# Earlier loading of the first PEER query weights and keys, with new weight slots and a rebalanced row schedule for segment 0

A Trainium2 kernel in raw Bass, reviewed for correctness before it was run.

## The reference

~~~python
import jax
import jax.numpy as jnp
from jax import lax
import numpy as np
D_MODEL = 1024
BATCH = 1
SEQ = 128
DEPTH = 2
DEC_BATCH = 1
DEC_SEQ = 512
PAST_LEN = 128
GRID_W = 64
N_EVEN = (DEPTH + 1) // 2
N_ODD = DEPTH // 2
N_ATTN_LAYERS = N_EVEN
N_MOD = 6
EPS = 1e-6
CONV_WIDTH = 512
CONV_KERNEL = 31
N_HEADS = 8
N_KV_HEADS = 2
HEAD_DIM = 64
ATTN_WIDTH = N_HEADS * HEAD_DIM
KV_WIDTH = N_KV_HEADS * HEAD_DIM
Q_BLOCK = 128
ROPE_THETA = 10000.0
FOURIER_GROUPS = 4
FOURIER_GROUP_DIM = 128
FOURIER_WIDTH = FOURIER_GROUPS * FOURIER_GROUP_DIM
SHORT_WIDTH = 512
SHORT_KERNEL = 3
EVEN_IN = 2 * CONV_WIDTH + ATTN_WIDTH + 2 * KV_WIDTH
EVEN_OUT = CONV_WIDTH + ATTN_WIDTH
ODD_IN = FOURIER_WIDTH + 3 * SHORT_WIDTH
ODD_OUT = FOURIER_WIDTH + SHORT_WIDTH
PEER_HEADS = 8
PEER_KEYS = 128
PEER_EXPERTS = PEER_KEYS * PEER_KEYS
PEER_QDIM = 256
PEER_HALF = PEER_QDIM // 2
PEER_TOPK = 16
PEER_TOKEN_BLOCK = 128
kernel_name = 'hybrid_diffusion_prefix_trunk_step'
def rms_norm(x, g):
    xf = x.astype(jnp.float32)
    y = xf * lax.rsqrt(jnp.mean(xf * xf, axis=-1, keepdims=True) + EPS)
    return (y * g.astype(jnp.float32)).astype(x.dtype)
def layer_norm(x, g, b):
    xf = x.astype(jnp.float32)
    mu = jnp.mean(xf, axis=-1, keepdims=True)
    xc = xf - mu
    var = jnp.mean(xc * xc, axis=-1, keepdims=True)
    y = xc * lax.rsqrt(var + EPS) * g.astype(jnp.float32) + b.astype(jnp.float32)
    return y.astype(x.dtype)
def depthwise_conv(x, w):
    return lax.conv_general_dilated(x, w[:, None, :], window_strides=(1,), padding='SAME',
                                    dimension_numbers=('NWC', 'WIO', 'NWC'),
                                    feature_group_count=x.shape[-1])
def axial_rope_tables(n_tokens):
    rows = n_tokens // GRID_W
    row = jnp.repeat(jnp.arange(rows), GRID_W).astype(jnp.float32)
    col = jnp.tile(jnp.arange(GRID_W), rows).astype(jnp.float32)
    half = HEAD_DIM // 2
    inv = ROPE_THETA ** (-jnp.arange(0, half, 2, dtype=jnp.float32) / half)
    ang = jnp.concatenate([row[:, None] * inv, col[:, None] * inv], axis=-1)
    return jnp.cos(ang), jnp.sin(ang)
def apply_rope(x, cos, sin):
    xf = x.astype(jnp.float32).reshape(*x.shape[:-1], HEAD_DIM // 2, 2)
    x1, x2 = xf[..., 0], xf[..., 1]
    cc = cos[None, :, None, :]
    ss = sin[None, :, None, :]
    out = jnp.stack([x1 * cc - x2 * ss, x1 * ss + x2 * cc], axis=-1)
    return out.reshape(x.shape).astype(x.dtype)
def block_attention(q, k, v):
    b, tq = q.shape[0], q.shape[1]
    grp = N_HEADS // N_KV_HEADS
    nblk = tq // Q_BLOCK
    qb = jnp.moveaxis(q.reshape(b, nblk, Q_BLOCK, N_KV_HEADS, grp, HEAD_DIM), 1, 0)
    kf = k.astype(jnp.float32)
    vf = v.astype(jnp.float32)
    scale = HEAD_DIM ** -0.5
    def one_block(qblk):
        s = jnp.einsum('bqkgd,bskd->bkgqs', qblk.astype(jnp.float32), kf) * scale
        p = jax.nn.softmax(s, axis=-1)
        return jnp.einsum('bkgqs,bskd->bqkgd', p, vf).astype(q.dtype)
    o = lax.map(one_block, qb)
    return jnp.moveaxis(o, 0, 1).reshape(b, tq, ATTN_WIDTH)
def even_mixer(h, p, ctx_k, ctx_v, rope):
    b, t, _ = h.shape
    proj = h @ p['w_in']
    s1 = CONV_WIDTH
    s2 = 2 * CONV_WIDTH
    s3 = s2 + ATTN_WIDTH
    s4 = s3 + KV_WIDTH
    a_val, a_gate, q, k, v = jnp.split(proj, [s1, s2, s3, s4], axis=-1)
    a = a_val * jax.nn.sigmoid(a_gate)
    a = depthwise_conv(a, p['conv_w']) + p['conv_b']
    a = jax.nn.silu(layer_norm(a, p['ln_g'], p['ln_b']))
    q = rms_norm(q.reshape(b, t, N_HEADS, HEAD_DIM), p['q_g'])
    k = rms_norm(k.reshape(b, t, N_KV_HEADS, HEAD_DIM), p['k_g'])
    v = v.reshape(b, t, N_KV_HEADS, HEAD_DIM)
    if rope is None:
        attn = block_attention(q, k, v)
    else:
        cos, sin = rope
        q = apply_rope(q, cos, sin)
        k = apply_rope(k, cos, sin)
        attn = block_attention(q, jnp.concatenate([ctx_k, k], axis=1),
                               jnp.concatenate([ctx_v, v], axis=1))
    out = jnp.concatenate([a, attn], axis=-1) @ p['w_out']
    return out, k, v
def odd_mixer(h, p):
    b, t, _ = h.shape
    proj = h @ p['w_in']
    f, g_b, g_c, hv = jnp.split(proj, [FOURIER_WIDTH, FOURIER_WIDTH + SHORT_WIDTH,
                                       FOURIER_WIDTH + 2 * SHORT_WIDTH], axis=-1)
    ff = f.reshape(b, t, FOURIER_GROUPS, FOURIER_GROUP_DIM).astype(jnp.float32)
    ff = jnp.fft.fft2(ff, axes=(1, 3), norm='ortho').real
    ff = ff.astype(h.dtype).reshape(b, t, FOURIER_WIDTH)
    sd = g_b * depthwise_conv(g_c * hv, p['short_w'])
    return jnp.concatenate([ff, sd], axis=-1) @ p['w_out']
def peer(h, wq, keys, u_tab, v_tab):
    b, t, d = h.shape
    blocks = h.reshape(-1, PEER_TOKEN_BLOCK, d)
    keys_f = keys.astype(jnp.float32)
    def one_block(xb):
        n = xb.shape[0]
        q = (xb @ wq).reshape(n, PEER_HEADS, 2, PEER_HALF).astype(jnp.float32)
        s = jnp.einsum('nhpd,hpkd->nhpk', q, keys_f)
        sv, si = lax.top_k(s, PEER_TOPK)
        cand = sv[:, :, 0, :, None] + sv[:, :, 1, None, :]
        cidx = si[:, :, 0, :, None] * PEER_KEYS + si[:, :, 1, None, :]
        cand = cand.reshape(n, PEER_HEADS, PEER_TOPK * PEER_TOPK)
        cidx = cidx.reshape(n, PEER_HEADS, PEER_TOPK * PEER_TOPK)
        fv, fi = lax.top_k(cand, PEER_TOPK)
        eidx = jnp.take_along_axis(cidx, fi, axis=-1)
        gate = jax.nn.softmax(fv, axis=-1)
        ue = jnp.take(u_tab, eidx, axis=0)
        act = jax.nn.gelu(jnp.einsum('nhkd,nd->nhk', ue, xb).astype(jnp.float32))
        ve = jnp.take(v_tab, eidx, axis=0)
        return jnp.einsum('nhk,nhkd->nd', (gate * act).astype(xb.dtype), ve)
    return lax.map(one_block, blocks).reshape(b, t, d)
def modulate(x, g, shift, scale):
    return rms_norm(x, g) * (1 + scale) + shift
def setup_inputs(seed: int = 0) -> dict:
    key = jax.random.key(seed)
    ks = jax.random.split(key, 32)
    f32 = jnp.float32
    def nrm(k, shape, scale):
        return jax.random.normal(k, shape, f32) * scale
    def gain(k, shape):
        return 1.0 + 0.01 * jax.random.normal(k, shape, f32)
    cache_shape = (DEC_BATCH, N_ATTN_LAYERS, PAST_LEN, N_KV_HEADS, HEAD_DIM)
    return {
        'x_prompt': nrm(ks[0], (BATCH, SEQ, D_MODEL), 1.0),
        'x_sample': nrm(ks[1], (DEC_BATCH, DEC_SEQ, D_MODEL), 1.0),
        'cache_k': nrm(ks[2], cache_shape, 1.0),
        'cache_v': nrm(ks[3], cache_shape, 1.0),
        'c': nrm(ks[4], (DEC_BATCH, D_MODEL), 1.0),
        'c_ctx': nrm(ks[5], (D_MODEL,), 1.0),
        'w_mod': nrm(ks[6], (DEPTH, D_MODEL, N_MOD * D_MODEL), 0.5 * D_MODEL ** -0.5),
        'b_mod': nrm(ks[7], (DEPTH, N_MOD * D_MODEL), 0.01),
        'norm_mix_g': gain(ks[8], (DEPTH, D_MODEL)),
        'norm_ffn_g': gain(ks[9], (DEPTH, D_MODEL)),
        'w_in_even': nrm(ks[10], (N_EVEN, D_MODEL, EVEN_IN), D_MODEL ** -0.5),
        'w_out_even': nrm(ks[11], (N_EVEN, EVEN_OUT, D_MODEL), EVEN_OUT ** -0.5),
        'conv_dw_w': nrm(ks[12], (N_EVEN, CONV_KERNEL, CONV_WIDTH), CONV_KERNEL ** -0.5),
        'conv_dw_b': nrm(ks[13], (N_EVEN, CONV_WIDTH), 0.01),
        'conv_ln_g': gain(ks[14], (N_EVEN, CONV_WIDTH)),
        'conv_ln_b': nrm(ks[15], (N_EVEN, CONV_WIDTH), 0.01),
        'q_norm_g': gain(ks[16], (N_EVEN, HEAD_DIM)),
        'k_norm_g': gain(ks[17], (N_EVEN, HEAD_DIM)),
        'w_in_odd': nrm(ks[18], (N_ODD, D_MODEL, ODD_IN), D_MODEL ** -0.5),
        'w_out_odd': nrm(ks[19], (N_ODD, ODD_OUT, D_MODEL), ODD_OUT ** -0.5),
        'short_conv_w': nrm(ks[20], (N_ODD, SHORT_KERNEL, SHORT_WIDTH), SHORT_KERNEL ** -0.5),
        'peer_wq': nrm(ks[21], (DEPTH, D_MODEL, PEER_HEADS * PEER_QDIM), D_MODEL ** -0.5),
        'peer_keys': nrm(ks[22], (DEPTH, PEER_HEADS, 2, PEER_KEYS, PEER_HALF), PEER_HALF ** -0.5),
        'peer_u': nrm(ks[23], (DEPTH, PEER_EXPERTS, D_MODEL), D_MODEL ** -0.5),
        'peer_v': nrm(ks[24], (DEPTH, PEER_EXPERTS, D_MODEL), 0.5),
        'final_norm_g': gain(ks[25], (D_MODEL,)),
    }
def reference(x_prompt, x_sample, cache_k, cache_v, c, c_ctx, w_mod, b_mod, norm_mix_g, norm_ffn_g,
              w_in_even, w_out_even, conv_dw_w, conv_dw_b, conv_ln_g, conv_ln_b, q_norm_g, k_norm_g,
              w_in_odd, w_out_odd, short_conv_w, peer_wq, peer_keys, peer_u, peer_v, final_norm_g):
    rope = axial_rope_tables(x_sample.shape[1])
    def modulation(l, cond):
        m = jax.nn.silu(cond) @ w_mod[l] + b_mod[l]
        return m.reshape(cond.shape[0], 1, N_MOD, D_MODEL)
    xc = x_prompt
    xs = x_sample
    new_k = []
    new_v = []
    for l in range(DEPTH):
        mc = modulation(l, c_ctx[None, :])
        ms = modulation(l, c)
        hc = modulate(xc, norm_mix_g[l], mc[:, :, 0], mc[:, :, 1])
        hs = modulate(xs, norm_mix_g[l], ms[:, :, 0], ms[:, :, 1])
        if l % 2 == 0:
            j = l // 2
            p = {'w_in': w_in_even[j], 'w_out': w_out_even[j], 'conv_w': conv_dw_w[j],
                 'conv_b': conv_dw_b[j], 'ln_g': conv_ln_g[j], 'ln_b': conv_ln_b[j],
                 'q_g': q_norm_g[j], 'k_g': k_norm_g[j]}
            oc, kc, vc = even_mixer(hc, p, None, None, None)
            new_k.append(kc)
            new_v.append(vc)
            o_s, _, _ = even_mixer(hs, p, cache_k[:, j], cache_v[:, j], rope)
        else:
            j = l // 2
            p = {'w_in': w_in_odd[j], 'w_out': w_out_odd[j], 'short_w': short_conv_w[j]}
            oc = odd_mixer(hc, p)
            o_s = odd_mixer(hs, p)
        xc = xc + mc[:, :, 2] * oc
        xs = xs + ms[:, :, 2] * o_s
        hc = modulate(xc, norm_ffn_g[l], mc[:, :, 3], mc[:, :, 4])
        hs = modulate(xs, norm_ffn_g[l], ms[:, :, 3], ms[:, :, 4])
        xc = xc + mc[:, :, 5] * peer(hc, peer_wq[l], peer_keys[l], peer_u[l], peer_v[l])
        xs = xs + ms[:, :, 5] * peer(hs, peer_wq[l], peer_keys[l], peer_u[l], peer_v[l])
    y_prompt = rms_norm(xc, final_norm_g)
    y_sample = rms_norm(xs, final_norm_g)
    new_cache_k = jnp.stack(new_k, axis=1)
    new_cache_v = jnp.stack(new_v, axis=1)
    return (y_prompt, y_sample, new_cache_k, new_cache_v)
_drawn_inputs = setup_inputs
def setup_inputs(seed=0):
    import zlib
    import numpy as np
    out = dict(_drawn_inputs(seed))
    spreads = {}
    factors = {'cache_k': 5.205,
     'cache_v': 4.702,
     'norm_mix_g': 5.815,
     'norm_ffn_g': 26.031,
     'conv_dw_b': 7.739,
     'conv_ln_g': 97.827,
     'conv_ln_b': 87.942,
     'q_norm_g': 8.0,
     'k_norm_g': 5.77,
     'final_norm_g': 171.949}
    for name, (base, spread) in spreads.items():
        noise = np.random.default_rng([zlib.crc32(name.encode()), seed]).standard_normal(out[name].shape)
        drawn = base * np.exp(spread * noise) if base else spread * noise
        out[name] = jnp.asarray(drawn.astype(out[name].dtype))
    for name, factor in factors.items():
        out[name] = (out[name] * factor).astype(out[name].dtype)
    return out
~~~

## The kernel before

This version passed the check below.

Parts that the change does not touch are left out, as marked.

~~~python
from contextlib import ExitStack
import numpy as np
import concourse.bass as bass
from concourse import mybir
F32 = mybir.dt.float32
U32 = mybir.dt.uint32
ALU = mybir.AluOpType
ACT = mybir.ActivationFunctionType
AX = mybir.AxisListType.X
P = 128
D = 1024
DC = D // P
HEADS = 8
TOPK = 16
KEYS = 128
EXPERTS = KEYS * KEYS
EPS = 1e-6
NU = 8
NV = 8
NW = 3
NWA = 9
WC = 256
QUARTER = P // 4
V_LAG = 8
LATE = 4
WEIGH = 6
DIAG_AT = (10, 13, 0, 4)
GROUPS = TOPK // 4
NEG = -3.0e38
CONVK = 31
CW_ROWS = CONVK + 3
PAD = CONVK // 2
HD = 64
QK = 640
BOX = 1024
BOXES = 2
CTX, SMP = 0, 1
BLOCKS = {CTX: [0], SMP: [1, 2, 3, 4]}
PARTS = {CTX: ((0, 1),), SMP: ((0, 1), (1, 4))}
MOD_SLICES = ((0, 8), (8, 24))
FIRST_ORDER = ([("wmod", s) for s in range(8)] + [("win", 0), ("win", 2), ("wmod", 8), ("win", 1), ("win", 3), ("wmod", 9),
               ("wmod", 10), ("win", 4), ("win", 5), ("win", 6)] + [("wmod", s) for s in range(11, 24)])
BESIDE_HEAD = ((13, 14), (15, 16), (17, 18), (19, 20), (21, 22), (23,), (), ())
RATES = {(0, SMP): {"norm": 1, "vg": 5, "vg_end": 2, "qkv": 5, "attend": (3, 3, 3, 3), "conv_norm": (4, 4), "out": (1, 2),
                    "norm2": (1, 1), "slice": (2, 4)},
         (1, CTX): {"norm": 2, "f": 1, "cv": 2, "Y": 1, "ff": 1, "out": (1,), "norm2": (2,), "slice": (4,)},
         (1, SMP): {"start": 12, "norm": 1, "f": 2, "f_end": 4, "cv": 4, "cv_end": 4, "Y": 1, "ff": 1, "out": (1, 2),
                    "norm2": (1, 1), "slice": (2, 4)}}
MOD_RATE = 2
LAST_HEAD = 4
CTX_EARLY = 14
ODD_STEPS = (("fT", 0), ("fT", 1), ("cv", 0), ("cv", 1), ("fT", 2), ("fT", 3),
             ("gb", 0), ("gb", 1), ("cv", 2), ("cv", 3), ("gb", 2), ("gb", 3))
ODD_SLICES = ((0, ("fT", 1)), (4, ("cv", 1)), (6, ("cv", 1)), (1, ("fT", 3)),
              (2, ("gb", 1)), (5, ("cv", 3)), (7, ("cv", 3)), (3, ("gb", 3)))
ROWS = HEADS * TOPK
def behind(seg, r):
    if r >= TOPK + V_LAG:
        return seg, r - TOPK - V_LAG
    if isinstance(seg, int) and seg == 0:
        return None
    return seg - 1, r + ROWS - TOPK - V_LAG
def plan_boxes():
    keys = []
    def mod(l, part):
        if part == 0:
# ... lines 67 to 69 left out
    def mix(l, g):
        nb = len(BLOCKS[g])
        if l == 1:
            keys.append(("cwT", l, g))
# ... lines 74 to 125 left out
def plan_weights():
    order = []
    def mod(l, part):
        for s in range(*MOD_SLICES[part]):
            order.append((("wmod", l, s), None, 1))
    def last_use(s, g):
        return ("vg", g, 1 if s in (0, 2) else 3) if s < 4 else ("qkv", g, len(BLOCKS[g]) - 1)
    def mix(l, g):
        if (l, g) == (0, CTX):
            for kind, s in FIRST_ORDER:
                order.append((("wmod", 0, s), None, 1) if kind == "wmod" else (("win", 0, CTX, s), last_use(s, CTX), 1))
        elif l == 0:
            for s in (0, 2, 1, 3, 4, 5, 6):
                order.append((("win", l, g, s), last_use(s, g), 1))
        else:
            for s, (name, c) in ODD_SLICES:
                order.append((("win", l, g, s), (name, g, c), 1))
        for q, (lo, hi) in enumerate(PARTS[g]):
            for s in range(4):
                order.append((("wout", l, g, q, s), ("out", l, g, s, hi - 1), 1))
            for s in range(8):
                order.append((("wq", l, g, q, s), ("q", l, g, q, 2 * s + 1), 2))
    mix(0, CTX)
    mix(0, SMP)
    mod(1, 0)
    mod(1, 1)
    mix(1, CTX)
    mix(1, SMP)
    plan, counts, user = {}, [0] * NWA, [None] * NWA
    early = len(FIRST_ORDER) + 4
    for n, entry in enumerate(order):
        key, last, dmas = entry
        slot = n % NWA if n < early else (n - early) % NW
        counts[slot] += 16 * dmas
        plan[key] = (slot, counts[slot], user[slot])
        user[slot] = entry
    return plan
def build(nc, T, outs):
    boxes = plan_boxes()
    weights = plan_weights()
    y_prompt, y_sample, new_k, new_v = outs
    with ExitStack() as ctx:
        def sb(name, shape, dt=F32):
            return ctx.enter_context(nc.sbuf_tensor(name, shape, dt))
        def sem(name):
            return ctx.enter_context(nc.semaphore(name))
        def dram(name, shape):
            return nc.dram_tensor(name, shape, F32, kind="Internal").ap()
        modrow = dram("modrow", [2, 2, 6, D])
        xa = dram("xa", [10, P, D])
        xb = dram("xb", [5, P, D])
        hs = dram("hs", [10, P, D])
        sc = dram("sc", [80, P, 2, KEYS])
        ident = sb("ident", [P, P])
# ... lines 180 to 215 left out
        XM = sb("XM", [P, 4, D])
        HT = sb("HT", [P, 4096])
        CAT = sb("CAT", [P, 4096])
        BC = sb("BC", [P, 3, D])
        AR = sb("AR", [P, 7300])
        st = sb("st", [P, 64])
        ps_v = ctx.enter_context(nc.psum_tensor("ps_v", [P, D], F32))
        ps_box = [ctx.enter_context(nc.psum_tensor(f"ps_box{i}", [P, BOX], F32)) for i in range(BOXES)]
        h_cur = ctx.enter_context(nc.psum_tensor("h_cur", [P, D], F32))
# ... lines 225 to 253 left out
        named = {}
        def S(*key):
            name = "_".join(str(k) for k in key)
            if name not in named:
# ... lines 258 to 321 left out
        def index(n):
            return n if isinstance(n, int) else n.value()
        def fill(pe, key):
            box, use = boxes[key]
            if use:
                pe.wait_ge(box_free[box], use)
            return ps_box[box]
        def filled(ins, key):
            ins.then_inc(box_ready[boxes[key][0]], 1)
        def take(eng, key):
            box, use = boxes[key]
            eng.wait_ge(box_ready[box], use + 1)
            return ps_box[box]
        def give(ins, key):
            ins.then_inc(box_free[boxes[key][0]], 1)
        def given(eng, key):
            box, use = boxes[key]
            eng.wait_ge(box_free[box], use + 1)
        def slot_view(slot):
            if slot < NW:
                home = w_slots[:, slot, 0:DC * WC]
            elif slot < NW + 4:
                home = v_ring[:, 2 * (slot - NW):2 * (slot - NW) + 2, :].rearrange("p n d -> p (n d)")
            else:
                home = seg_bufs[:, 2 * (slot - NW - 4):2 * (slot - NW - 4) + 2, :].rearrange("p n d -> p (n d)")
            return home.rearrange("p (c n) -> p c n", c=DC)
        def weight(pe, key):
            slot, count, _ = weights[key]
            pe.wait_ge(w_landed[slot], count)
            return slot_view(slot)
        def weight_keys(key):
            return w_slots[:, weights[key][0], DC * WC:DC * WC + 2 * P].rearrange("p (j d) -> p j d", j=2)
        def load_weight(sp, key, src, col, extra=None):
            slot, _, before = weights[key]
            if before is not None and before[0][0] == "wmod":
                sp.wait_ge(S("wmod_read", before[0][1]), before[0][2] + 1)
            elif before is not None:
                box, use = boxes[before[1]]
                sp.wait_ge(box_ready[box], use + 1)
            sp.dma_start(slot_view(slot), src.rearrange("(c p) n -> p c n", p=P)[:, :, col:col + WC]).then_inc(w_landed[slot], 16)
            if extra is not None:
                sp.dma_start(weight_keys(key), extra).then_inc(w_landed[slot], 16)
        def tokens(g):
            return P * len(BLOCKS[g])
        def ht(g):
            return HT[:, 0:8 * tokens(g)].rearrange("p (c t) -> p c t", c=8)
        def cat(b):
# ... lines 369 to 382 left out
        Q_AT, K_AT, V_AT, MU_AT, RS_AT, CW_AT = 2168, 4216, 5496, 6136, 6648, 7160
# ... lines 384 to 404 left out
        def apart(l, g, q):
            return l == 0 and q == 0
        def h2_tile(l, g, b):
            return CAT[:, D:2 * D] if apart(l, g, 0 if b < PARTS[g][0][1] else 1) else XM[:, b, :]
        def small(b):
# ... lines 410 to 472 left out
        def _(sp):
# ... lines 474 to 481 left out
            def mod(l, part):
                for s in range(*MOD_SLICES[part]):
                    load_weight(sp, ("wmod", l, s), T["w_mod"][l], s * WC)
            def rows_out(l, part, first, end):
                for j in range(2):
                    at = P * 4 * (first - MOD_SLICES[part][0] // 4)
# ... lines 488 to 490 left out
            def mod_out(l, part):
# ... lines 492 to 495 left out
                sp.wait_ge(S("mod_out", l), 32 * (part + 1))
            def load_bc(l, g, m, slot, name):
                sp.dma_start(BC[:, slot, :], modrow[l, g, m].partition_broadcast(P)).then_inc(S(name, l, g), 16)
            def mix_in(l, g):
                bc_in(l, g)
# ... lines 501 to 504 left out
            def x_in(l, g):
                for b in range(len(BLOCKS[g])):
                    if l == 1:
                        src = xb[BLOCKS[g][b]]
# ... lines 509 to 513 left out
            def even_in(g):
                for s in (0, 2, 1, 3, 4, 5, 6):
                    load_weight(sp, ("win", 0, g, s), T["w_in_even"][0], s * WC)
                    if s == 3:
                        box, use = boxes[("hT", 0, g, 3)]
                        sp.wait_ge(box_ready[box], use + 1)
                        sp.dma_start(raw[:, 512:640], T["cache_k"][0, 0].rearrange("t v d -> t (v d)")).then_inc(S("cache_in"), 16)
                        sp.dma_start(v_t[:, 0, :], T["cache_v"][0, 0].rearrange("t v d -> t (v d)")).then_inc(S("cache_in"), 16)
            def kv_out():
                sp.wait_ge(S("rot", CTX), 1)
                sp.dma_start(new_k[0, 0].rearrange("t v d -> t (v d)"), rot[:, 512:640]).then_inc(S("kv_out"), 16)
                sp.dma_start(new_v[0, 0].rearrange("t v d -> t (v d)"), v_t[:, 0, :]).then_inc(S("kv_out"), 16)
            def odd_in(g):
                for s, _ in ODD_SLICES:
                    load_weight(sp, ("win", 1, g, s), T["w_in_odd"][0], s * WC)
                box, use = boxes[("gb", g, 3)]
                sp.wait_ge(box_ready[box], use + 1)
                sp.dma_start(dft_t(g), T["dft_ctx" if g == CTX else "dft_smp"]).then_inc(S("dft_in", g), 16)
            def wout_in(l, g, q):
                for s in range(4):
                    load_weight(sp, ("wout", l, g, q, s), T["w_out_even" if l == 0 else "w_out_odd"][0], s * WC)
            def out_in(l, g, q):
                if q == 0:
                    sp.wait_ge(S("h_tok", l, g), len(BLOCKS[g]))
                    load_bc(l, g, 2, 2, "bc_gate")
                    load_bc(l, g, 4, 0, "bc_ffn")
                    load_bc(l, g, 3, 1, "bc_ffn")
                wout_in(l, g, q)
                out_end(l, g, q)
            def out_end(l, g, q):
                lo, hi = PARTS[g][q]
                sp.wait_ge(S("x_mixed", l, g), q + 1)
                for b in range(lo, hi):
                    sp.dma_start(xa[seg_of(l, g, b)], XM[:, b, :]).then_inc(S("xa_out", l, g), 16)
            def prep(l, g, q):
                lo, hi = PARTS[g][q]
                for s in range(8):
                    load_weight(sp, ("wq", l, g, q, s), T["peer_wq"][l], s * WC,
                                extra=T["peer_keys"][l].rearrange("h j k d -> k (h j) d")[:, 2 * s:2 * s + 2, :])
                    if s == 1:
                        for b in range(lo, hi):
                            sp.wait_ge(S("h2_tok", l, g), b + 1)
                            sp.dma_start(hs[seg_of(l, g, b)], h2_tile(l, g, b)).then_inc(S("hs_out", l, g), 16)
                        sp.wait_ge(S("hs_out", l, g), 16 * hi)
                        sp.wait_ge(S("xa_out", l, g), 16 * hi)
                        if (l, g) == (0, CTX):
                            load_h(0)
                            load_seg(0, 0, CTX)
                        elif g == SMP:
                            load_h(5 * l + 1 + q)
            def final_in():
                box, use = boxes[("q", 1, SMP, 0, 15)]
                sp.wait_ge(box_ready[box], use + 1)
                sp.dma_start(final_g, T["final_norm_g"].partition_broadcast(P)).then_inc(fg_landed, 16)
            def prep_end(l, g, q):
                for h in (6, 7):
                    stored(sp, l, g, q, h)
            def load_h(seg):
                wait(sp, h_ready, seg)
                sp.dma_start(h_next[:, :], hs[index(seg)]).then_inc(h_landed, 16)
            def load_seg(seg, l, g):
                sp.dma_start(x_seg[:, :], xa[index(seg)]).then_inc(seg_landed, 16)
                sp.dma_start(g_seg[:, :], modrow[l, g, 5].partition_broadcast(P)).then_inc(seg_landed, 16)
            def store_seg(seg, l):
# ... lines 578 to 585 left out
            def segment(seg, l, g, l_before):
                load_h(seg + 1)
                store_seg(seg - 1, l_before)
                load_seg(seg, l, g)
            mod_in(0)
            for n, (kind, s) in enumerate(FIRST_ORDER):
                if kind == "wmod":
                    load_weight(sp, ("wmod", 0, s), T["w_mod"][0], s * WC)
                else:
                    load_weight(sp, ("win", 0, CTX, s), T["w_in_even"][0], s * WC)
                if (kind, s) == ("wmod", 2):
                    x_in(0, CTX)
                elif (kind, s) == ("wmod", 7):
                    tables_load()
                elif (kind, s) == ("wmod", 20):
                    kv_out()
                    sp.wait_ge(S("mod_taken", 0), 12)
                    rows_out(0, 1, 2, 3)
            sp.wait_ge(S("mod_out", 0), 32)
            load_bc(0, CTX, 2, 2, "bc_gate")
            wout_in(0, CTX, 0)
            sp.wait_ge(S("mod_taken", 0), 24)
            sp.wait_ge(S("mod_row", 0), 8)
            rows_out(0, 1, 3, 6)
            rows_out(0, 0, 0, 2)
            sp.wait_ge(S("kv_out"), 32)
            sp.wait_ge(S("mod_out", 0), 96)
            load_bc(0, CTX, 4, 0, "bc_ffn")
            load_bc(0, CTX, 3, 1, "bc_ffn")
            out_end(0, CTX, 0)
            prep(0, CTX, 0)
            mix_in(0, SMP)
            prep_end(0, CTX, 0)
            even_in(SMP)
            out_in(0, SMP, 0)
            prep(0, SMP, 0)
            store_seg(0, 0)
            load_seg(1, 0, SMP)
            out_in(0, SMP, 1)
            prep(0, SMP, 1)
            prep_end(0, SMP, 1)
            store_seg(1, 0)
            load_seg(2, 0, SMP)
            mod_in(1)
            mod_rows_in(sp, 1, (0, 1))
            for part in range(2):
                mod(1, part)
            for part in range(2):
                mod_out(1, part)
            load_h(3)
            segment(3, 0, SMP, 0)
            mix_in(1, CTX)
            store_seg(3, 0)
            load_seg(4, 0, SMP)
            odd_in(CTX)
            out_in(1, CTX, 0)
            prep(1, CTX, 0)
            load_h(5)
            prep_end(1, CTX, 0)
            store_seg(4, 0)
            load_seg(5, 1, CTX)
            mix_in(1, SMP)
            odd_in(SMP)
# ... lines 649 to 661 left out
        def _(pool):
# ... lines 663 to 666 left out
            def gather_u(i, h, k):
                wait(pool, dots_done, 16 * i + k - NU + 1)
                pool.indirect_dma_start(out=u_ring[:, k % NU, :], out_offset=None, in_=u_rows,
                                        in_offset=bass.IndirectOffsetOnAxis(ap=idx[:, h % 2, k:k + 1], axis=0)
                                        ).then_inc(u_landed[k % NU], 16)
            def gather_v(i, h, k):
                if k == 0:
                    wait(pool, idx_v_done, i + 1)
                if k % 4 == 0:
                    wait(pool, vsum_done, GROUPS * i + k // 4 - 1)
                pool.indirect_dma_start(out=v_ring[:, k % NV, :], out_offset=None, in_=v_rows,
                                        in_offset=bass.IndirectOffsetOnAxis(ap=idx_v[:, h % 2, k:k + 1], axis=0)
                                        ).then_inc(v_landed[k % NV], 16)
            def step(seg, h, first=False):
                i = seg * 8 + h
                wait(pool, topk_done, i + 1)
                for c in range(GROUPS):
                    for k in range(4 * c, 4 * c + 4):
                        gather_u(i, h, k)
                    for k in range(4 * c, 4 * c + 4):
                        if k < V_LAG and not first and not (isinstance(i, int) and i == 1):
                            gather_v(i - 2, h - 2, k + V_LAG)
                        elif k >= V_LAG and not first:
                            gather_v(i - 1, h - 1, k - V_LAG)
            for i in range(16):
                step(i // 8, i % 8, first=i == 0)
            with Segments(pool, 2, 4, per_seg) as seg:
                for h in range(HEADS):
                    step(seg, h)
            for i in range(32, 56):
                step(i // 8, i % 8)
            with Segments(pool, 7, 9, per_seg) as seg:
                for h in range(HEADS):
                    step(seg, h)
            for h in range(HEADS):
                step(9, h)
            for k in range(V_LAG, TOPK):
                gather_v(78, 6, k)
            for k in range(TOPK):
                gather_v(79, 7, k)
        @block.tensor
        def _(pe):
# ... lines 709 to 811 left out
            def even_qkv(g, beside=lambda: None):
# ... lines 813 to 829 left out
                for b in range(nb):
# ... lines 831 to 840 left out
                    filled(last, ("qkT", g, b))
            def attend(g, b, beside=lambda h: None, cut=lambda h: None):
                nk = n_keys(g)
                q, k = q_t(g), k_t(g)
# ... lines 845 to 875 left out
                filled(last, ("oT", g, b))
            def conv_norm(g, q):
                lo, hi = PARTS[g][q]
                t = P * (hi - lo)
# ... lines 880 to 923 left out
            def mix_out(l, g, q):
# ... lines 925 to 931 left out
                for s in range(4):
                    w = weight(pe, ("wout", l, g, q, s))
                    for b in range(lo, hi):
                        box = fill(pe, ("out", l, g, s, b))
                        for c in range(8):
                            last = nc.tensor.matmul(box[:, 0:WC], cat(b)[:, c, :], w[:, c, :],
                                                    start=(c == 0), stop=(c == 7))
                        filled(last, ("out", l, g, s, b))
                        rows(rate(l, g, "out", q))
            def scores(l, g, q, first=0, end=8):
                lo, hi = PARTS[g][q]
                t = P * (hi - lo)
                given(pe, ("h2T", l, g, hi - 1))
                for s in range(first, end):
                    w = weight(pe, ("wq", l, g, q, s))
                    kr = weight_keys(("wq", l, g, q, s))
                    box = fill(pe, ("kyT", l, g, q, s))
                    for j in range(2):
                        last = nc.tensor.transpose(box[:, j * P:(j + 1) * P], kr[:, j, :], ident[:, :])
                    filled(last, ("kyT", l, g, q, s))
                    for j in range(2):
                        box = fill(pe, ("q", l, g, q, 2 * s + j))
                        filled(proj_t(box[:, 0:t], w, j * P, h2_t(g, q)), ("q", l, g, q, 2 * s + j))
                        rows(rate(l, g, "slice", q) // 2)
                    given(pe, ("kyT", l, g, q, s))
                    for j in range(2):
                        n = 2 * s + j
                        given(pe, ("q", l, g, q, n))
                        box = fill(pe, ("sc", l, g, q, n))
                        for b in range(hi - lo):
                            last = nc.tensor.matmul(box[:, b * P:(b + 1) * P], q_sb(g, q, j)[:, b * P:(b + 1) * P],
                                                    ky_sb(g, q)[:, j, :], start=True, stop=True)
                        filled(last, ("sc", l, g, q, n))
            def slices(which):
                for s in which:
                    mod_slices(0, None, s, s + 1)
            cond(0)
            slices(range(6))
            turn_h(0, CTX, "hT", "h_tok")
            slices((6, 7))
            mod_turn()
            cw_turn(0, CTX)
            even_a(CTX, lambda c: slices(((), (8,), (), (9, 10))[c]))
            even_qkv(CTX, lambda: slices((11, 12)))
            attend(CTX, 0, lambda h: slices(BESIDE_HEAD[h]))
            conv_norm(CTX, 0)
            mix_out(0, CTX, 0)
            turn_h(0, CTX, "h2T", "h2_tok", 0)
            scores(0, CTX, 0, 0, 2)
            start(0)
            scores(0, CTX, 0, 2, 8)
            rows(TOPK)
            turn_h(0, SMP, "hT", "h_tok")
            even_a(SMP)
            even_qkv(SMP)
            attend(SMP, 0)
            conv_norm(SMP, 0)
            mix_out(0, SMP, 0)
            turn_h(0, SMP, "h2T", "h2_tok", 0)
            scores(0, SMP, 0)
            attend(SMP, 1, cut=next_segment)
            attend(SMP, 2)
            attend(SMP, 3)
            conv_norm(SMP, 1)
            mix_out(0, SMP, 1)
            turn_h(0, SMP, "h2T", "h2_tok", 1)
            scores(0, SMP, 1)
            rows(ROWS - place[1])
# ... lines 1000 to 1002 left out
            for part in range(2):
                mod_slices(1, fill(pe, ("mod", 1, part)), *MOD_SLICES[part])
                pe.wait_ge(S("mod_taken", 1), MOD_SLICES[part][1])
                pe.sem_inc(box_ready[boxes[("mod", 1, part)][0]], 1)
                pe.sem_inc(box_free[boxes[("mod", 1, part)][0]], 1)
            rows(ROWS - place[1])
            start(3)
# ... lines 1010 to 1044 left out
        def _(act):
# ... lines 1046 to 1140 left out
            def cw_sb(l, g):
                rows = CW_ROWS if l == 0 else 3
                box = take(act, ("cwT", l, g))
                dst = cw if l == 0 else cw_odd
                act.wait_ge(S("xm_in", l, g), 16 * len(BLOCKS[g]))
                give(nc.scalar.activation(dst, box[:, 0:4 * rows].rearrange("p (c r) -> p c r", c=4), ACT.Copy), ("cwT", l, g))
            def norm(l, g, name, q=None):
                lo, hi = (0, len(BLOCKS[g])) if q is None else PARTS[g][q]
                at = 0 if name == "hT" else 12
# ... lines 1150 to 1154 left out
                for b in range(lo, hi):
                    if name == "hT" and b >= 2:
                        box, use = boxes[("hT", l, g, b - 2)]
                        act.wait_ge(box_ready[box], use + 1)
                    junk = h_tile(b) if q is None else CAT[:, b * D:(b + 1) * D]
                    chain(nc.scalar.activation(junk, XM[:, b, :], ACT.Square, accum_out=st[:, at + b:at + b + 1]))
# ... lines 1161 to 1192 left out
            def even_qkv(g):
# ... lines 1194 to 1197 left out
                for b in range(len(BLOCKS[g])):
# ... lines 1199 to 1210 left out
                    give(nc.scalar.activation(k_t(g)[:, :, (b + off) * P:(b + off + 1) * P],
                                              box[:, 512:768].rearrange("p (v t) -> p v t", v=2), ACT.Copy), ("qkT", g, b))
            def attend(g, b, cut=lambda h: None):
                nk = n_keys(g)
                for h in range(HEADS):
# ... lines 1216 to 1218 left out
                    if n:
                        bx, use = boxes[("PT", g, (n - 1) // 8, (n - 1) % 8)]
                        act.wait_ge(box_ready[bx], use + 1)
                    give(nc.scalar.activation(prob[:, 0:nk], box[:, 0:nk], ACT.Exp, bias=st[:, 46 + n % 2:47 + n % 2],
                                              scale=HD ** -0.5, accum_out=st[:, 52 + n % 4:53 + n % 4]), ("S", g, b, h))
                    box = take(act, ("PT", g, b, h))
                    if n:
                        bx, use = boxes[("O", g, (n - 1) // 8, (n - 1) % 8)]
                        act.wait_ge(box_ready[bx], use + 1)
                    give(nc.scalar.activation(prob_t[:, 0:nk // P, :], box[:, 0:nk].rearrange("p (b n) -> p b n", n=P), ACT.Copy),
                         ("PT", g, b, h))
# ... lines 1230 to 1232 left out
                give(nc.scalar.activation(cat(b)[:, 4:8, :], box[:, 0:512].rearrange("p (c t) -> p c t", c=4), ACT.Copy),
                     ("oT", g, b))
            def conv_norm(g, q):
                lo, hi = PARTS[g][q]
                t = P * (hi - lo)
# ... lines 1238 to 1270 left out
            def mix_out(l, g, q):
                lo, hi = PARTS[g][q]
                rows(rate(l, g, "out", q) * 4 * (hi - lo))
            def scores(l, g, q, first=0, end=8):
                lo, hi = PARTS[g][q]
                t = P * (hi - lo)
                if first == 0 and (g, q) == (SMP, 0):
                    act.wait_ge(S("hs_out", l, g), 16)
                for s in range(first, end):
                    box = take(act, ("kyT", l, g, q, s))
# ... lines 1281 to 1314 left out
                scores(l, g, 0, 3, 4)
                stored(act, l, g, 0, 3)
            cond(0)
            small_in()
            norm(0, CTX, "hT")
            cw_sb(0, CTX)
            even_a(CTX)
            even_qkv(CTX)
            attend(CTX, 0)
            conv_norm(CTX, 0)
            norm(0, CTX, "h2T", 0)
            enter(0, 0, CTX)
            take_h(0)
            start(0)
            third(0, 0, CTX)
            scores(0, CTX, 0, 4, 8)
            rows(TOPK)
            all_stored(0, CTX, 0)
            norm(0, SMP, "hT")
            even_a(SMP)
            even_qkv(SMP)
            attend(SMP, 0)
            conv_norm(SMP, 0)
            mix_out(0, SMP, 0)
            norm(0, SMP, "h2T", 0)
            scores(0, SMP, 0)
            all_stored(0, SMP, 0)
            attend(SMP, 1, cut=next_segment)
            attend(SMP, 2)
            attend(SMP, 3)
            conv_norm(SMP, 1)
            mix_out(0, SMP, 1)
            norm(0, SMP, "h2T", 1)
            scores(0, SMP, 1)
            all_stored(0, SMP, 1)
# ... lines 1350 to 1395 left out
        def _(dve):
# ... lines 1397 to 1461 left out
            def seg_end(seg, l):
                wait(dve, vsum_done, 32 * seg + 32, "end")
                wait(dve, seg_landed, 32 * seg + 32)
                nc.vector.tensor_tensor(t_seg[:, :], ps_v[:, :], g_seg[:, :], ALU.mult).then_inc(acc_free, 1)
# ... lines 1466 to 1529 left out
            def unit_rows():
                dve.wait_ge(S("rms", "hT", 0, CTX), 1)
                chain(nc.vector.reciprocal(st[:, 8:9], st[:, 4:5]))
                nc.vector.tensor_scalar(h_tile(0), XM[:, 0, :], st[:, 8:9], None, ALU.mult).then_inc(S("h_tok", 0, CTX), 1)
            def norm(l, g, name, q=None):
                lo, hi = (0, len(BLOCKS[g])) if q is None else PARTS[g][q]
                at = 0 if name == "hT" else 12
                if q is None:
                    dve.wait_ge(S("bc_in", l, g), 32)
                else:
                    dve.wait_ge(S("bc_ffn", l, g), 32)
                    if not apart(l, g, q):
                        dve.wait_ge(S("xa_out", l, g), 16 * hi)
                for b in range(lo, hi):
                    dve.wait_ge(S("rms", name, l, g), b + 1)
# ... lines 1545 to 1547 left out
                    chain(nc.vector.scalar_tensor_tensor(dst, XM[:, b, :], r, BC[:, 0, :], ALU.mult, ALU.mult))
                    nc.vector.tensor_tensor(dst, dst, BC[:, 1, :], ALU.add).then_inc(S("h_tok" if name == "hT" else "h2_tok", l, g), 1)
                    rows(rate(l, g, "norm") if q is None else rate(l, g, "norm2", q))
            def even_a(g, beside=lambda c: None):
# ... lines 1552 to 1569 left out
            def even_qkv(g):
                dve.wait_ge(S("gain_in", CTX), 160)
                dve.wait_ge(tables_in, 48)
                if g == SMP:
                    dve.wait_ge(S("cache_in"), 32)
                    dup(raw[:, 512:640], g).then_inc(S("cache_dup"), 1)
                    box, use = boxes[("ckT", g)]
                    dve.wait_ge(box_ready[box], use + 1)
                for b in range(len(BLOCKS[g])):
                    given(dve, ("qkv", g, b))
# ... lines 1580 to 1585 left out
                    if b:
                        box, use = boxes[("qkT", g, b - 1)]
                        dve.wait_ge(box_ready[box], use + 1)
                    if g == CTX:
                        chain(nc.vector.tensor_tensor(rot, nrm, gain, ALU.mult))
# ... lines 1591 to 1601 left out
            def conv(g, q, lo, hi):
# ... lines 1603 to 1605 left out
                if lo == 0 and q == 0:
                    given(dve, ("vg", g, 3))
                    given(dve, ("cwT", 0, CTX))
                    if g == SMP:
                        box, use = boxes[("qkv", g, len(BLOCKS[g]) - 1)]
                        dve.wait_ge(box_ready[box], use + 1)
                for j in range(lo, hi):
                    for c in range(4):
# ... lines 1614 to 1621 left out
                        ins.then_inc(S("conv", g), 1)
            def attend(g, b, q, taps, beside=lambda h: None, cut=lambda h: None):
                nk = n_keys(g)
                def row_max(h):
# ... lines 1626 to 1631 left out
                for h in range(HEADS):
# ... lines 1633 to 1643 left out
                    if h == 0 and b:
                        bx, use = boxes[("oT", g, b - 1)]
                        dve.wait_ge(box_ready[bx], use + 1)
                    give(nc.vector.tensor_scalar(o_tok[:, h * HD:(h + 1) * HD], box[:, 0:HD], st[:, 56 + n % 4:57 + n % 4], None,
                                                 ALU.mult), ("O", g, b, h))
                    beside(h)
            def conv_norm(g, q):
                lo, hi = PARTS[g][q]
                t = P * (hi - lo)
# ... lines 1653 to 1683 left out
            def others(n):
                rows(n)
            def scores(l, g, q, first=0, end=8):
                rows(rate(l, g, "slice", q) // 2 * 2 * (end - first))
            def mix_out(l, g, q):
# ... lines 1689 to 1691 left out
                for s in range(4):
                    for b in range(lo, hi):
                        box = take(dve, ("out", l, g, s, b))
                        tmp = small(n)[:, 0:WC]
                        give(nc.vector.tensor_tensor(tmp, box[:, 0:WC], BC[:, 2, s * WC:(s + 1) * WC], ALU.mult), ("out", l, g, s, b))
                        given(dve, ("out", l, g, s, b))
                        x = XM[:, b, s * WC:(s + 1) * WC]
                        last = nc.vector.tensor_tensor(x, x, tmp, ALU.add)
                        n += 1
# ... lines 1701 to 1704 left out
                rows(rate(l, g, "out", q))
            slices(range(5))
            unit_rows()
            slices((5, 6, 7))
            even_a(CTX, lambda c: slices(((), (8,), (), (9, 10))[c]))
            conv(CTX, 0, 0, CTX_EARLY)
            even_qkv(CTX)
            slices((11, 12))
            attend(CTX, 0, 0, (CTX_EARLY, CONVK), lambda h: slices(BESIDE_HEAD[h]))
            conv_norm(CTX, 0)
            mix_out(0, CTX, 0)
            norm(0, CTX, "h2T", 0)
            topk(0, 0)
            topk(0, 1)
            start(0)
            rows(TOPK)
            norm(0, SMP, "hT")
            even_a(SMP)
            even_qkv(SMP)
            attend(SMP, 0, 0, (0, CONVK))
            conv_norm(SMP, 0)
            mix_out(0, SMP, 0)
            norm(0, SMP, "h2T", 0)
            scores(0, SMP, 0)
            attend(SMP, 1, 1, (0, 10), cut=next_segment)
            attend(SMP, 2, 1, (10, 20))
            attend(SMP, 3, 1, (20, CONVK))
            conv_norm(SMP, 1)
            mix_out(0, SMP, 1)
            norm(0, SMP, "h2T", 1)
            scores(0, SMP, 1)
            rows(ROWS - place[1])
# ... lines 1737 to 1744 left out
            rows(TOPK + V_LAG + 2)
            norm(1, CTX, "hT")
            odd_a(CTX)
            others(rate(1, CTX, "Y") + 4 * rate(1, CTX, "ff"))
# ... lines 1749 to 1779 left out
_INS = ["x_prompt", "x_sample", "cache_k", "cache_v", "c", "c_ctx", "w_mod", "b_mod", "norm_mix_g", "norm_ffn_g",
        "w_in_even", "w_out_even", "conv_dw_w", "conv_dw_b", "conv_ln_g", "conv_ln_b", "q_norm_g", "k_norm_g",
        "w_in_odd", "w_out_odd", "short_conv_w", "peer_wq", "peer_keys", "peer_u", "peer_v", "final_norm_g"]
_OUTS = [(1, P, D), (1, 4 * P, D), (1, 1, P, 2, HD), (1, 1, P, 2, HD)]
def shape_tables():
# ... lines 1785 to 1788 left out
    out = {"ident": np.eye(P), "dft_ch": np.concatenate([c, s], 1), "iota16": np.tile(np.arange(16.0), (P, 1))}
# ... lines 1790 to 1803 left out
def kernel(**inputs):
# ... lines 1805 to 1811 left out
    for name, a in list(given.items()) + list(shape_tables().items()):
        arrays[f"in_{name}_dram"] = a
        args[name] = nc.dram_tensor(f"in_{name}_dram", a.shape, _mybir.dt.from_np(a.dtype), kind="ExternalInput").ap()
    outs = [nc.dram_tensor(f"out_{i}_dram", shape, _mybir.dt.float32, kind="ExternalOutput").ap()
# ... lines 1816 to 1820 left out
~~~

## The change

The change brings the first context block's PEER inputs on chip sooner. All of layer 0's keys arrive in one transfer into the second half of `seg_bufs`. The eight query-weight slices are spread over seven slots, borrowing the `v_ring` homes, so that most of them land during the mixer instead of three at a time. `load_seg(0)`, the first V gathers and the weight plan move to suit, and eight more rows of segment 0 run before the sample mixer, with the later rates lowered to balance.

~~~diff
--- before.py
+++ after.py
@@ -37,18 +37,20 @@
 CTX, SMP = 0, 1
 BLOCKS = {CTX: [0], SMP: [1, 2, 3, 4]}
 PARTS = {CTX: ((0, 1),), SMP: ((0, 1), (1, 4))}
 MOD_SLICES = ((0, 8), (8, 24))
+WQ_SLOTS = (0, 1, 2, 3, 4, 5, 6, 0)
 FIRST_ORDER = ([("wmod", s) for s in range(8)] + [("win", 0), ("win", 2), ("wmod", 8), ("win", 1), ("win", 3), ("wmod", 9),
                ("wmod", 10), ("win", 4), ("win", 5), ("win", 6)] + [("wmod", s) for s in range(11, 24)])
 BESIDE_HEAD = ((13, 14), (15, 16), (17, 18), (19, 20), (21, 22), (23,), (), ())
-RATES = {(0, SMP): {"norm": 1, "vg": 5, "vg_end": 2, "qkv": 5, "attend": (3, 3, 3, 3), "conv_norm": (4, 4), "out": (1, 2),
+RATES = {(0, SMP): {"norm": 1, "vg": 4, "vg_end": 2, "qkv": 5, "attend": (3, 3, 3, 3), "conv_norm": (2, 4), "out": (1, 2),
                     "norm2": (1, 1), "slice": (2, 4)},
          (1, CTX): {"norm": 2, "f": 1, "cv": 2, "Y": 1, "ff": 1, "out": (1,), "norm2": (2,), "slice": (4,)},
          (1, SMP): {"start": 12, "norm": 1, "f": 2, "f_end": 4, "cv": 4, "cv_end": 4, "Y": 1, "ff": 1, "out": (1, 2),
                     "norm2": (1, 1), "slice": (2, 4)}}
 MOD_RATE = 2
 LAST_HEAD = 4
+EARLY_ROWS = 8
 CTX_EARLY = 14
 ODD_STEPS = (("fT", 0), ("fT", 1), ("cv", 0), ("cv", 1), ("fT", 2), ("fT", 3),
              ("gb", 0), ("gb", 1), ("cv", 2), ("cv", 3), ("gb", 2), ("gb", 3))
 ODD_SLICES = ((0, ("fT", 1)), (4, ("cv", 1)), (6, ("cv", 1)), (1, ("fT", 3)),
@@ -143,20 +145,25 @@
         for q, (lo, hi) in enumerate(PARTS[g]):
             for s in range(4):
                 order.append((("wout", l, g, q, s), ("out", l, g, s, hi - 1), 1))
             for s in range(8):
-                order.append((("wq", l, g, q, s), ("q", l, g, q, 2 * s + 1), 2))
+                order.append((("wq", l, g, q, s), ("q", l, g, q, 2 * s + 1), 1 if (l, g) == (0, CTX) else 2))
     mix(0, CTX)
     mix(0, SMP)
     mod(1, 0)
     mod(1, 1)
     mix(1, CTX)
     mix(1, SMP)
     plan, counts, user = {}, [0] * NWA, [None] * NWA
-    early = len(FIRST_ORDER) + 4
+    first = len(FIRST_ORDER) + 4
     for n, entry in enumerate(order):
         key, last, dmas = entry
-        slot = n % NWA if n < early else (n - early) % NW
+        if n < first:
+            slot = n % NWA
+        elif n < first + 8:
+            slot = WQ_SLOTS[n - first]
+        else:
+            slot = (n - first - 8) % NW
         counts[slot] += 16 * dmas
         plan[key] = (slot, counts[slot], user[slot])
         user[slot] = entry
     return plan
@@ -349,8 +356,11 @@
             slot, count, _ = weights[key]
             pe.wait_ge(w_landed[slot], count)
             return slot_view(slot)
         def weight_keys(key):
+            if key[1:3] == (0, CTX):
+                at = 2 * P * key[4]
+                return seg_bufs[:, 2:4, :].rearrange("p n d -> p (n d)")[:, at:at + 2 * P].rearrange("p (j d) -> p j d", j=2)
             return w_slots[:, weights[key][0], DC * WC:DC * WC + 2 * P].rearrange("p (j d) -> p j d", j=2)
         def load_weight(sp, key, src, col, extra=None):
             slot, _, before = weights[key]
             if before is not None and before[0][0] == "wmod":
@@ -531,8 +541,11 @@
                 sp.dma_start(dft_t(g), T["dft_ctx" if g == CTX else "dft_smp"]).then_inc(S("dft_in", g), 16)
             def wout_in(l, g, q):
                 for s in range(4):
                     load_weight(sp, ("wout", l, g, q, s), T["w_out_even" if l == 0 else "w_out_odd"][0], s * WC)
+            def wq_first(first, end):
+                for s in range(first, end):
+                    load_weight(sp, ("wq", 0, CTX, 0, s), T["peer_wq"][0], s * WC)
             def out_in(l, g, q):
                 if q == 0:
                     sp.wait_ge(S("h_tok", l, g), len(BLOCKS[g]))
                     load_bc(l, g, 2, 2, "bc_gate")
@@ -555,12 +568,9 @@
                             sp.wait_ge(S("h2_tok", l, g), b + 1)
                             sp.dma_start(hs[seg_of(l, g, b)], h2_tile(l, g, b)).then_inc(S("hs_out", l, g), 16)
                         sp.wait_ge(S("hs_out", l, g), 16 * hi)
                         sp.wait_ge(S("xa_out", l, g), 16 * hi)
-                        if (l, g) == (0, CTX):
-                            load_h(0)
-                            load_seg(0, 0, CTX)
-                        elif g == SMP:
+                        if g == SMP:
                             load_h(5 * l + 1 + q)
             def final_in():
                 box, use = boxes[("q", 1, SMP, 0, 15)]
                 sp.wait_ge(box_ready[box], use + 1)
@@ -603,20 +613,32 @@
                     rows_out(0, 1, 2, 3)
             sp.wait_ge(S("mod_out", 0), 32)
             load_bc(0, CTX, 2, 2, "bc_gate")
             wout_in(0, CTX, 0)
+            sp.dma_start(seg_bufs[:, 2:4, :].rearrange("p n d -> p (n d)").rearrange("p (j d) -> p j d", d=P),
+                         T["peer_keys"][0].rearrange("h j k d -> k (h j) d")).then_inc(S("keys_in"), 16)
             sp.wait_ge(S("mod_taken", 0), 24)
             sp.wait_ge(S("mod_row", 0), 8)
             rows_out(0, 1, 3, 6)
             rows_out(0, 0, 0, 2)
+            wq_first(0, 4)
             sp.wait_ge(S("kv_out"), 32)
             sp.wait_ge(S("mod_out", 0), 96)
             load_bc(0, CTX, 4, 0, "bc_ffn")
             load_bc(0, CTX, 3, 1, "bc_ffn")
+            wq_first(4, 7)
             out_end(0, CTX, 0)
-            prep(0, CTX, 0)
+            sp.wait_ge(S("h2_tok", 0, CTX), 1)
+            sp.dma_start(hs[0], h2_tile(0, CTX, 0)).then_inc(S("hs_out", 0, CTX), 16)
+            wq_first(7, 8)
+            sp.wait_ge(S("hs_out", 0, CTX), 16)
+            sp.wait_ge(S("xa_out", 0, CTX), 16)
+            load_h(0)
             mix_in(0, SMP)
             prep_end(0, CTX, 0)
+            box, use = boxes[("kyT", 0, CTX, 0, 7)]
+            sp.wait_ge(box_ready[box], use + 1)
+            load_seg(0, 0, CTX)
             even_in(SMP)
             out_in(0, SMP, 0)
             prep(0, SMP, 0)
             store_seg(0, 0)
@@ -687,10 +709,13 @@
                         if k < V_LAG and not first and not (isinstance(i, int) and i == 1):
                             gather_v(i - 2, h - 2, k + V_LAG)
                         elif k >= V_LAG and not first:
                             gather_v(i - 1, h - 1, k - V_LAG)
-            for i in range(16):
-                step(i // 8, i % 8, first=i == 0)
+            step(0, 0, first=True)
+            box, use = boxes[("q", 0, CTX, 0, 13)]
+            pool.wait_ge(box_ready[box], use + 1)
+            for i in range(1, 16):
+                step(i // 8, i % 8)
             with Segments(pool, 2, 4, per_seg) as seg:
                 for h in range(HEADS):
                     step(seg, h)
             for i in range(32, 56):
@@ -943,8 +968,10 @@
                 t = P * (hi - lo)
                 given(pe, ("h2T", l, g, hi - 1))
                 for s in range(first, end):
                     w = weight(pe, ("wq", l, g, q, s))
+                    if (l, g) == (0, CTX):
+                        pe.wait_ge(S("keys_in"), 16)
                     kr = weight_keys(("wq", l, g, q, s))
                     box = fill(pe, ("kyT", l, g, q, s))
                     for j in range(2):
                         last = nc.tensor.transpose(box[:, j * P:(j + 1) * P], kr[:, j, :], ident[:, :])
@@ -979,9 +1006,9 @@
             turn_h(0, CTX, "h2T", "h2_tok", 0)
             scores(0, CTX, 0, 0, 2)
             start(0)
             scores(0, CTX, 0, 2, 8)
-            rows(TOPK)
+            rows(TOPK + EARLY_ROWS)
             turn_h(0, SMP, "hT", "h_tok")
             even_a(SMP)
             even_qkv(SMP)
             attend(SMP, 0)
@@ -1326,10 +1353,11 @@
             enter(0, 0, CTX)
             take_h(0)
             start(0)
             third(0, 0, CTX)
+            rows(TOPK)
             scores(0, CTX, 0, 4, 8)
-            rows(TOPK)
+            rows(EARLY_ROWS)
             all_stored(0, CTX, 0)
             norm(0, SMP, "hT")
             even_a(SMP)
             even_qkv(SMP)
@@ -1716,9 +1744,9 @@
             norm(0, CTX, "h2T", 0)
             topk(0, 0)
             topk(0, 1)
             start(0)
-            rows(TOPK)
+            rows(TOPK + EARLY_ROWS)
             norm(0, SMP, "hT")
             even_a(SMP)
             even_qkv(SMP)
             attend(SMP, 0, 0, (0, CONVK))
~~~

## The check

The check is the build for the chip, then a run in the instruction-level simulator with its race detector on. The run must end, and the outputs must be finite and agree with the reference within bounds. The ways it can end:

A. it passes
B. a data race: two accesses to the same memory (SBUF, PSUM or DRAM) that nothing orders, a PSUM bank conflict among them
C. a semaphore race: a wait that different increments can meet, or an increment or clear that is not ordered with a wait and can change what the wait sees
D. deadlock or hang: instructions wait on each other for ever, whether the build finds the cycle, the simulator stops, or the run times out
E. NaN or inf turns up in an output or on the way
F. wrong values: finite, but they differ from the reference by more than the check allows
G. a read of memory that was never written or still holds another tile's data, or an access out of bounds
H. the build refuses the kernel: no space, an operand or instruction that the hardware rules do not allow, or a check of the builder such as low-precision accumulation
I. the chip stops the program with an error

## The review, before the run

**Slot arithmetic.** `FIRST_ORDER` has 31 entries, so `first` is 35. The four `wout` slices are n = 31..34 and take slots 4, 5, 6 and 7. `slot_view` puts slot 7 at `seg_bufs[:, 0:2]` and slot 8 at `seg_bufs[:, 2:4]`. Slot 8 is used at n = 8, 17 and 26. Entries 18..30 are wmod 11..23, so n = 26 is wmod 19.

**Keys into `seg_bufs[:, 2:4, :]` (least trusted).** The new `sp.dma_start(seg_bufs[:, 2:4, :]...)` overwrites slot 8 but does not go through `load_weight`, so no wait is derived from the slot's last user. Freeing wmod 19 needs `wmod_read` at 20 or more.

The waits SP has passed by then are these:
- wmod 20..23 reuse slots 0..3, last held by wmod 11..14, so they wait for 12..15.
- `wout` 0..3 reuse the slots of wmod 15..18, so they wait for 16..19.
- `mod_taken` has been waited on only to 12, and `mod_out` to 32.
- `load_bc` waits on nothing.

The strongest guarantee is therefore 19, one slice short. The wait that would cover it, `sp.wait_ge(S("mod_taken", 0), 24)`, stands on the line after the DMA.

On PE, `BESIDE_HEAD` places slices 17 and 18 beside head 2 and slices 19 and 20 beside head 3. When slice 18 releases SP, PE still has attention work to do before it reads slot 8. The 1 MiB key transfer can run into that read.

Nothing orders the write after the read. PE's `w_landed[8]` wait covers only the old load, and `keys_in` is waited on only later, in `scores`. SP also never waits for wmod 19's own landing, and the Trainium skill's DMA page says that sharing a queue does not order two DMAs' writes. If the overwrite won, slice 19 (the last quarter of the FFN scale row, m = 4) would be computed from keys.

**Query-weight slots: safe.** wq 0..3 wait for wmod 20..23 through `wmod_read` 21..24. wq 4..6 wait for `out` 0..2. wq 7 reuses slot 0 after `q` 1. Each context wq now has one DMA, matching the count `1 if (l, g) == (0, CTX) else 2`. Sample weights restart at slot 0 behind wq 7's `q` 15.

**V gathers against wq 3..6: safe.** The first `gather_v` comes in step 1. Pool first waits for `("q", 0, CTX, 0, 13)`, the last product of slice 6, so PE has finished with slots 3..6.

**Key view: safe.** `key[4]` is s, and 2·128·s plus 256 ends at 2048. The source gives [128, 16, 128], matching the destination. PE waits for `keys_in` at 16, and the single DMA adds 16.

**`load_seg(0)`: safe.** It now waits for `kyT` 7, so the last key transposes are complete. Its consumer, `seg_end`, still waits for `seg_landed` 32. `load_h(0)` follows `h2_tok`, which comes after `wout` 3 is read. The offset of `h_next` inside `seg_bufs` is not shown, but the change puts `load_seg` and not `load_h` behind `kyT` 7, which fits `h_next` lying outside 2:4.

**Deadlock: none found.** ACT now does `rows(TOPK)` before scores 4..8. The same rows on DVE need head 0's U gathers, which Pool issues before its new wait. `behind` returns None for the first 24 rows of segment 0, so no V sum is needed from PE. Pool's wait for `q` 13 needs ACT's scores, which come after those 16 rows and before head 1's rows. The three engines agree on 24 early rows.

**BC and XM reuse.** `mix_in(0, SMP)` follows explicit waits on `h2_tok`, `hs_out` and `xa_out`, so it looks sound.

**Rates.** They change only the interleaving; the remainder is still drained by `rows(ROWS - place[1])`.

Chances: A 8%, B 80%, C 1%, D 4%, E 1%, F 4%, G 1%, H 1%, I 0%.

Forecast: B

## The result

The version failed with a data race.

~~~text
RaceCondition: Single-core race (core 0)
WRITE(seg_bufs) without proper synchronization with prior op WRITE(seg_bufs) that updates w_landed8 to 48, but this WRITE only waited on w_landed8 >= 32. The prior op is SDMA packets on HWDGE queue of SP (qSPDynamicHW) engines 0,1,2,3,4,5,6,7,8,9,10,11,12,13,14,15 (#33 on engine 0).
Prior Instruction I-103 :  SP DMACopy wait:S[box_ready0]>=5 out=[dt.float32@seg_bufs_set+2048:[[4096, 128], [256, 8], [1, 256]]] in=[dt.float32@in_w_mod_dram_set+4864:[[6144, 128], [786432, 8], [1, 256]]] queue=qSPDynamicHW mode=Copy oob_is_err=True cce_op=AluOpType.bypass single_packet=False ant_dge_precooked=True  update:S[w_landed8]+=16
Current Instruction I-128 :  SP DMACopy out=[dt.float32@seg_bufs_set+2048:[[4096, 128], [128, 16], [1, 128]]] in=[dt.float32@in_peer_keys_dram_set:[[512, 32], [16384, 16], [1, 512]]] queue=qSPDynamicHW mode=Copy oob_is_err=True cce_op=AluOpType.bypass single_packet=False dst_dge_shape=(262144, 4, 512, 16, 1048576, 32, 0, 1) ant_dge_precooked=False  update:S[keys_in]+=16
~~~

## The repair

A later version passed the same check. Against the failing version:

~~~diff
--- before.py
+++ after.py
@@ -608,22 +608,22 @@
                 elif (kind, s) == ("wmod", 7):
                     tables_load()
                 elif (kind, s) == ("wmod", 20):
                     kv_out()
                     sp.wait_ge(S("mod_taken", 0), 12)
                     rows_out(0, 1, 2, 3)
             sp.wait_ge(S("mod_out", 0), 32)
             load_bc(0, CTX, 2, 2, "bc_gate")
             wout_in(0, CTX, 0)
+            sp.wait_ge(S("mod_taken", 0), 24)
+            sp.wait_ge(S("mod_row", 0), 8)
             sp.dma_start(seg_bufs[:, 2:4, :].rearrange("p n d -> p (n d)").rearrange("p (j d) -> p j d", d=P),
                          T["peer_keys"][0].rearrange("h j k d -> k (h j) d")).then_inc(S("keys_in"), 16)
-            sp.wait_ge(S("mod_taken", 0), 24)
-            sp.wait_ge(S("mod_row", 0), 8)
             rows_out(0, 1, 3, 6)
             rows_out(0, 0, 0, 2)
             wq_first(0, 4)
             sp.wait_ge(S("kv_out"), 32)
             sp.wait_ge(S("mod_out", 0), 96)
             load_bc(0, CTX, 4, 0, "bc_ffn")
             load_bc(0, CTX, 3, 1, "bc_ffn")
             wq_first(4, 7)
             out_end(0, CTX, 0)
~~~

## Why

**The fault.** The new key load writes memory that a weight slot still owns, and no wait in front of it covers that slot's last user:

`sp.dma_start(seg_bufs[:, 2:4, :].rearrange("p n d -> p (n d)").rearrange("p (j d) -> p j d", d=P),`

By `slot_view`, slot 8 is `seg_bufs[:, 2:4, :]`. The plan gives slot 8 to entries n = 8, 17 and 26 of `FIRST_ORDER`, which are win 0, win 6 and wmod 19. Each load adds 16 to `w_landed[8]`, so the counts are 16, 32 and 48.

The tool's prior instruction is wmod 19. It reads `in_w_mod_dram_set+4864`, which is 19 × 256, and brings `w_landed8` to 48. Its own `box_ready0>=5` is the wait that `load_weight` derives from slot 8's previous user, win 6. The keys cover the same elements: 2048 to 4095 of each 4096-element row.

**Where 32 comes from.** I-128 carries no wait of its own, so it is ordered only by what SP waited for earlier. When `box_ready0` passed 5, PE had used win 6, and PE does that only after `w_landed[8]` reaches 32. So SP knows of 32.

SP would know of 48 by waiting for `w_landed[8]` at 48 itself, or for something that PE or a later engine does after PE's own wait for it. Of the printed waits before the key load, the latest are these:
- The loads of wmod 20 to 23 take slots 0 to 3 from wmod 11 to 14, and wait for `wmod_read` 12 to 15.
- The four `wout` loads take slots 4 to 7 from wmod 15 to 18, and wait for 16 to 19.
- `mod_taken` is awaited to 12 and `mod_out` to 32, for row 2 (slices 8 to 11).
- `kv_out` waits for `rot`, which belongs to the qkv stage before attention.

A count of 19 covers slices 0 to 18, one short of slice 19. Both loads are issued by SP, but that does not order their writes. So the second write to `seg_bufs` has no order after the first, which is the message.

The same gap leaves PE's read of slice 19 unordered with the key write. The tool stopped at the write pair, so no run shows that second race reported.

**The repair.** It moves two waits from behind the key load to in front of it. By reading, `sp.wait_ge(S("mod_taken", 0), 24)` does the work. All 24 slices have been taken; each was multiplied by PE before that, and PE waits for `w_landed[8]` at 48 before it reads wmod 19. The wait therefore orders the key write after both the landing and the read. This is a cure, not a silencing, because the order is real. The passing run agrees.

`sp.wait_ge(S("mod_row", 0), 8)` moved along with it. Behind the wait for `mod_taken` at 24 it probably plays no part. The lines that raise `mod_row` and `mod_taken` are left out, so this is not proved, and a run with only one of the two waits moved was not run.

The repair touches nothing else. The new slots, Pool's wait, the later `load_seg(0, 0, CTX)`, the row schedule and the rates are the same in the failing and the passing version, so none of them is at fault.

**Not settled.** A smaller count, such as `mod_taken` 20, was not run. What the later start of the key load costs in time is not shown.

## On a chip

Yes, it could: the Trainium skill's DMA page says that DMAs on one queue or engine are not ordered in their writes, and the code lets the keys land before PE has read slice 19. In that case the last quarter of modulation row 4 would be computed from keys, or, if the older load landed last, the keys would be spoilt. How often the timing would allow either is not shown.

## The review in hindsight

The forecast was right, and it named the exact line. Two steps decided it. The review mapped `seg_bufs[:, 2:4]` to slot 8 with wmod 19 as its last user. It then listed waits that SP had passed, leaving out the one on `rot` in `kv_out`, which does not change the count, and found that "The strongest guarantee is therefore 19, one slice short." It also pointed to `sp.wait_ge(S("mod_taken", 0), 24)` on the line after the DMA as the covering wait, and that is one of the two waits the repair moves.

The emphasis differed slightly from the tool. The review put PE's read of slice 19 first and gave the landing of wmod 19 one sentence: "SP also never waits for wmod 19's own landing". The landing is what the tool reported. Both follow from the same missing wait, so neither the letter nor the cause changes.

## What to carry to other kernels

When a load is taken out of a helper that derives its wait from a slot plan, find the slot's last user by counting through the plan, and show that a wait already passed covers it. Counts of earlier neighbours do not help: here `wmod_read` at 19 covered the slice before the one that mattered. The wait must cover both the earlier DMA's landing and the engine's read of it, since the Trainium skill's DMA page gives no write order between DMAs on one queue. A covering wait one line below the DMA does not order that DMA.
